# A change to a kernel

A Trainium2 kernel in Tile. Each change is traced through the code before it is run; then its result is given, and at the end why.

## The reference

~~~python
import math
import jax, jax.numpy as jnp
from jax import lax
import numpy as np
D_MODEL = 1024
BATCH = 1
SEQ = 512
DEPTH = 1
PLE_DIM = 256
D_POOL = 512
POOL_WINDOWS = (2, 4, 8, 16)
N_POOL_GROUPS = len(POOL_WINDOWS)
POOL_GROUP = D_POOL // N_POOL_GROUPS
D_ATTN = D_MODEL - D_POOL
N_HEADS = 8
HEAD_DIM = D_ATTN // N_HEADS
MOBA_BLOCK = 256
MOBA_TOPK = 3
Q_CHUNK = 32
NUM_BUCKETS = 32
MAX_DISTANCE = 128
D_FF = 2816
CONV_WIDTH = 3
EPS = 1e-6
D_IN = D_POOL + 3 * D_ATTN
kernel_name = "hybrid_pool_moba_convffn_block"
def rms_norm(x, g):
    xf = x.astype(jnp.float32)
    y = xf * lax.rsqrt(jnp.mean(xf * xf, axis=-1, keepdims=True) + EPS)
    return (y * g.astype(jnp.float32)).astype(x.dtype)
def pool_mixer(u, w_pool, pool_scale):
    B, S, _ = u.shape
    uf = u.astype(jnp.float32)
    cpad = jnp.pad(jnp.cumsum(uf, axis=1), ((0, 0), (1, 0), (0, 0)))
    pos = jnp.arange(S)
    outs = []
    for g, w in enumerate(POOL_WINDOWS):
        c_g = cpad[:, :, g * POOL_GROUP:(g + 1) * POOL_GROUP]
        lagged = jnp.pad(c_g[:, :S + 1 - w], ((0, 0), (w - 1, 0), (0, 0)))
        count = jnp.minimum(pos + 1, w).astype(jnp.float32)[None, :, None]
        mean = (c_g[:, 1:] - lagged) / count
        outs.append(mean - uf[:, :, g * POOL_GROUP:(g + 1) * POOL_GROUP])
    pooled = jnp.stack(outs, axis=2)
    mixed = jnp.einsum('bsgc,gcd->bsgd', pooled, w_pool.astype(jnp.float32))
    return (mixed.reshape(B, S, D_POOL) * pool_scale.astype(jnp.float32)).astype(u.dtype)
def rel_bucket(dist):
    n = jnp.maximum(dist, 0)
    max_exact = NUM_BUCKETS // 2
    nf = jnp.maximum(n, 1).astype(jnp.float32)
    large = max_exact + (jnp.log(nf / max_exact) / math.log(MAX_DISTANCE / max_exact)
                         * (NUM_BUCKETS - max_exact)).astype(jnp.int32)
    large = jnp.minimum(large, NUM_BUCKETS - 1)
    return jnp.where(n < max_exact, n, large)
def moba_attention(q, k, v, rel_bias):
    B, S = q.shape[0], q.shape[1]
    nb = -(-S // MOBA_BLOCK)
    s_pad = nb * MOBA_BLOCK
    pad = ((0, 0), (0, s_pad - S), (0, 0), (0, 0))
    q, k, v = [jnp.pad(t, pad).transpose(0, 2, 1, 3) for t in (q, k, v)]
    k_blk = k.reshape(B, N_HEADS, nb, MOBA_BLOCK, HEAD_DIM)
    v_blk = v.reshape(B, N_HEADS, nb, MOBA_BLOCK, HEAD_DIM)
    k_mean = jnp.mean(k_blk.astype(jnp.float32), axis=3)
    gate = jnp.einsum('bhsd,bhnd->bhsn', q.astype(jnp.float32), k_mean)
    q_blk_idx = jnp.arange(s_pad) // MOBA_BLOCK
    past = jnp.arange(nb)[None, :] < q_blk_idx[:, None]
    gate = jnp.where(past, gate, -jnp.inf)
    n_sel = min(MOBA_TOPK, nb)
    _, sel = lax.top_k(gate, n_sel)
    sel_valid = sel < q_blk_idx[:, None]
    scale = HEAD_DIM ** -0.5
    bias_t = rel_bias.astype(jnp.float32).T
    b_idx = jnp.arange(B)[:, None, None, None]
    h_idx = jnp.arange(N_HEADS)[None, :, None, None]
    key_off = jnp.arange(MOBA_BLOCK)
    n_sel_keys = n_sel * MOBA_BLOCK
    def chunk(ci):
        start = ci * Q_CHUNK
        qc = lax.dynamic_slice_in_dim(q, start, Q_CHUNK, axis=2)
        sc = lax.dynamic_slice_in_dim(sel, start, Q_CHUNK, axis=2)
        vc = lax.dynamic_slice_in_dim(sel_valid, start, Q_CHUNK, axis=2)
        t = start + jnp.arange(Q_CHUNK)
        j = start // MOBA_BLOCK
        k_sel = k_blk[b_idx, h_idx, sc]
        v_sel = v_blk[b_idx, h_idx, sc]
        key_pos = sc[..., None] * MOBA_BLOCK + key_off
        bias_sel = bias_t[h_idx[..., None], rel_bucket(t[:, None, None] - key_pos)]
        l_sel = jnp.einsum('bhqd,bhqnkd->bhqnk', qc, k_sel).astype(jnp.float32) * scale + bias_sel
        l_sel = jnp.where(vc[..., None], l_sel, -jnp.inf)
        k_own = lax.dynamic_index_in_dim(k_blk, j, axis=2, keepdims=False)
        v_own = lax.dynamic_index_in_dim(v_blk, j, axis=2, keepdims=False)
        d_own = t[:, None] - (j * MOBA_BLOCK + key_off)[None, :]
        bias_own = bias_t[:, rel_bucket(d_own)]
        l_own = jnp.einsum('bhqd,bhkd->bhqk', qc, k_own).astype(jnp.float32) * scale + bias_own
        l_own = jnp.where(d_own >= 0, l_own, -jnp.inf)
        logits = jnp.concatenate([l_sel.reshape(B, N_HEADS, Q_CHUNK, n_sel_keys), l_own], axis=-1)
        probs = jax.nn.softmax(logits, axis=-1).astype(v.dtype)
        p_sel = probs[..., :n_sel_keys].reshape(B, N_HEADS, Q_CHUNK, n_sel, MOBA_BLOCK)
        p_own = probs[..., n_sel_keys:]
        return (jnp.einsum('bhqnk,bhqnkd->bhqd', p_sel, v_sel)
                + jnp.einsum('bhqk,bhkd->bhqd', p_own, v_own))
    outs = lax.map(chunk, jnp.arange(s_pad // Q_CHUNK))
    out = outs.transpose(1, 0, 3, 2, 4).reshape(B, s_pad, N_HEADS, HEAD_DIM)[:, :S]
    return out.reshape(B, S, D_ATTN)
def conv_ffn(h, w_up, conv_w, conv_b, w_down):
    S = h.shape[1]
    gate, val = jnp.split(h @ w_up, 2, axis=-1)
    gp = jnp.pad(gate, ((0, 0), (CONV_WIDTH - 1, 0), (0, 0)))
    conv = conv_b + gp[:, 0:S] * conv_w[0]
    for kk in range(1, CONV_WIDTH):
        conv = conv + gp[:, kk:kk + S] * conv_w[kk]
    return (jax.nn.gelu(conv, approximate=True) * val) @ w_down
def setup_inputs(seed: int = 0) -> dict:
    key = jax.random.key(seed)
    ks = jax.random.split(key, 20)
    f32 = jnp.float32
    nrm = lambda k, shape, s: jax.random.normal(k, shape, f32) * s
    gain = lambda k: 1.0 + nrm(k, (DEPTH, D_MODEL), 0.05)
    return {
        "x": nrm(ks[0], (BATCH, SEQ, D_MODEL), 1.0),
        "p": nrm(ks[1], (DEPTH, BATCH, SEQ, PLE_DIM), 1.0),
        "rel_bias": nrm(ks[2], (NUM_BUCKETS, N_HEADS), 0.5),
        "g_mix_pre": gain(ks[3]),
        "g_mix_post": gain(ks[4]),
        "g_ffn_pre": gain(ks[5]),
        "g_ffn_post": gain(ks[6]),
        "w_in": nrm(ks[7], (DEPTH, D_MODEL, D_IN), D_MODEL ** -0.5),
        "w_pool": nrm(ks[8], (DEPTH, N_POOL_GROUPS, POOL_GROUP, POOL_GROUP), POOL_GROUP ** -0.5),
        "pool_scale": 1.0 + nrm(ks[9], (DEPTH, D_POOL), 0.1),
        "w_out": nrm(ks[10], (DEPTH, D_MODEL, D_MODEL), D_MODEL ** -0.5),
        "w_up": nrm(ks[11], (DEPTH, D_MODEL, 2 * D_FF), D_MODEL ** -0.5),
        "conv_w": nrm(ks[12], (DEPTH, CONV_WIDTH, D_FF), CONV_WIDTH ** -0.5),
        "conv_b": nrm(ks[13], (DEPTH, D_FF), 0.02),
        "w_down": nrm(ks[14], (DEPTH, D_FF, D_MODEL), D_FF ** -0.5),
        "w_ple": nrm(ks[15], (DEPTH, PLE_DIM, D_MODEL), PLE_DIM ** -0.5),
        "w_ple_gate": nrm(ks[16], (DEPTH, D_MODEL, D_MODEL), D_MODEL ** -0.5),
    }
def reference(x, p, rel_bias, g_mix_pre, g_mix_post, g_ffn_pre, g_ffn_post, w_in, w_pool,
              pool_scale, w_out, w_up, conv_w, conv_b, w_down, w_ple, w_ple_gate):
    B, S, _ = x.shape
    for i in range(DEPTH):
        h = rms_norm(x, g_mix_pre[i])
        proj = h @ w_in[i]
        u, q, k, v = jnp.split(proj, [D_POOL, D_POOL + D_ATTN, D_POOL + 2 * D_ATTN], axis=-1)
        y_pool = pool_mixer(u, w_pool[i], pool_scale[i])
        y_attn = moba_attention(q.reshape(B, S, N_HEADS, HEAD_DIM),
                                k.reshape(B, S, N_HEADS, HEAD_DIM),
                                v.reshape(B, S, N_HEADS, HEAD_DIM), rel_bias)
        y = jnp.concatenate([y_pool, y_attn], axis=-1) @ w_out[i]
        x = x + rms_norm(y, g_mix_post[i])
        h = rms_norm(x, g_ffn_pre[i])
        x = x + rms_norm(conv_ffn(h, w_up[i], conv_w[i], conv_b[i], w_down[i]), g_ffn_post[i])
        x = x + (p[i] @ w_ple[i]) * jax.nn.sigmoid(x @ w_ple_gate[i])
    return x
_drawn_inputs = setup_inputs
def setup_inputs(seed=0):
    import zlib
    import numpy as np
    out = dict(_drawn_inputs(seed))
    spreads = {}
    factors = {'conv_b': 5.198}
    for name, (base, spread) in spreads.items():
        noise = np.random.default_rng([zlib.crc32(name.encode()), seed]).standard_normal(out[name].shape)
        drawn = base * np.exp(spread * noise) if base else spread * noise
        out[name] = __import__('jax').numpy.asarray(drawn.astype(out[name].dtype))
    for name, factor in factors.items():
        out[name] = (out[name] * factor).astype(out[name].dtype)
    return out
~~~

## The kernel

This version passes the check below.

~~~python
import math
from contextlib import ExitStack
import numpy as np
import concourse.bass as bass
import concourse.tile as tile
from concourse import mybir
from concourse._compat import with_exitstack
from concourse.masks import make_identity
F32 = mybir.dt.float32
F32R = mybir.dt.float32r
AF = mybir.ActivationFunctionType
ALU = mybir.AluOpType
PSUM = bass.MemoryType.PSUM
DRAM = bass.MemoryType.DRAM
P = 128
S = 512
D = 1024
NT = S // P
KD = D // P
PLE = 256
H = 8
DH = 64
FF = 2816
NF = FF // P
EPS = 1e-6
VW = 640
MASKED = 3.0e38
GELU_C = math.sqrt(2.0 / math.pi)
GELU_A = 0.044715
class _Weights:
    RAW, PAIRS = 2, 6
    def __init__(self, nc, pool):
        self.nc, self.pool = nc, pool
        self.chunks, self.raw, self.pairs = [], {}, {}
        self.loaded = self.split = self.used = 0
    def cols(self, w, col):
        self.chunks.append((w[:, col:col + 256].rearrange("(k p) c -> p k c", p=P), 2))
    def rows(self, w, k0, n, col, width):
        src = w[k0 * P:(k0 + n) * P, col:col + width]
        self.chunks.append((src.rearrange("(k p) c -> p k c", p=P), 1))
    def load(self):
        c = self.loaded
        src, _ = self.chunks[c]
        raw = self.pool.tile([P, 2048], F32, tag="raw", name=f"raw{c}", bufs=self.RAW)
        self.raw[c] = raw.rearrange("p (a b) -> p a b", a=src.shape[1])
        self.nc.sync.dma_start(self.raw[c], src)
        self.loaded += 1
    def ahead(self, n):
        while self.split < min(self.used + n, 2 * len(self.chunks)):
            c, s = divmod(self.split, 2)
            while self.loaded <= c:
                self.load()
            raw, axis = self.raw[c], self.chunks[c][1]
            half = raw.shape[axis] // 2
            part = slice(s * half, (s + 1) * half)
            view = raw[:, part, :] if axis == 1 else raw[:, :, part]
            pair = []
            for kind in "hl":
                t = self.pool.tile([P, 1024], F32R, tag="w" + kind, name=f"w{kind}{self.split}", bufs=self.PAIRS)
                pair.append(t.rearrange("p (a b) -> p a b", a=view.shape[1]))
            self.nc.scalar.copy(pair[0], view)
            self.nc.vector.tensor_sub(pair[1], view, pair[0].bitcast(F32))
            self.pairs[self.split] = pair
            self.split += 1
            if s == 1:
                del self.raw[c]
                while self.loaded < min(c + 1 + self.RAW, len(self.chunks)):
                    self.load()
    def take(self):
        self.ahead(1)
        self.used += 1
        return self.pairs.pop(self.used - 1)
@with_exitstack
def hybrid_layer(ctx, tc, x, p, rel_bias, g_mix_pre, g_mix_post, g_ffn_pre, g_ffn_post, w_in, w_pool,
                 pool_scale, w_out, w_up, conv_w, conv_b, w_down, w_ple, w_ple_gate, onehot, out):
    nc = tc.nc
    act, dve, pool, pe, sp = nc.scalar, nc.vector, nc.gpsimd, nc.tensor, nc.sync
    const = ctx.enter_context(tc.tile_pool(name="const", bufs=1))
    small = ctx.enter_context(tc.tile_pool(name="small", bufs=6))
    keep = ctx.enter_context(tc.tile_pool(name="keep", bufs=1))
    wts = ctx.enter_context(tc.tile_pool(name="wts", bufs=1))
    psum = ctx.enter_context(tc.tile_pool(name="psum", bufs=1, space=PSUM))
    dram = ctx.enter_context(tc.tile_pool(name="dram", bufs=1, space=DRAM))
    banks = {"mm": 2, "s": 3, "pt": 3}
    def bank(name, tag="mm"):
        return psum.tile([P, 512], F32, tag=tag, name=name, bufs=banks[tag])
    W = _Weights(nc, wts)
    for k0 in (0, 4):
        W.rows(w_in, k0, 4, 1536, 512)
    W.cols(w_in, 512)
    W.cols(w_in, 1024)
    W.cols(w_in, 0)
    W.cols(w_in, 768)
    W.cols(w_in, 1280)
    W.cols(w_in, 256)
    for n in range(2):
        for k0 in (0, 4):
            W.rows(w_out, k0, 4, 512 * n, 512)
    W.rows(w_ple, 0, 2, 0, D)
    for fb in range(NF // 2):
        W.cols(w_up, 256 * fb)
        W.cols(w_up, FF + 256 * fb)
    for _ in range(2):
        for fb in range(NF // 2):
            W.rows(w_down, 2 * fb, 2, 0, D)
    for n in range(2):
        for k0 in (0, 4):
            W.rows(w_ple_gate, k0, 4, 512 * n, 512)
    def mm3(o, st, mv, first, last):
        pe.matmul(o, st[1], mv[0], start=first, stop=False)
        pe.matmul(o, st[0], mv[1], start=False, stop=False)
        pe.matmul(o, st[0], mv[0], start=False, stop=last)
    def split(pair, src):
        act.copy(pair[0], src)
        dve.tensor_sub(pair[1], src, pair[0].bitcast(F32))
    ident = const.tile([P, P], F32, name="ident")
    make_identity(nc, ident)
    mhalf = const.tile([P, 1], F32, name="mhalf")
    pool.memset(mhalf, -0.5)
    def gains(pl, g, name):
        t = pl.tile([P, D], F32, name=name)
        sp.dma_start(t, bass.AP(tensor=g.tensor, offset=g.offset, ap=[[0, P], [1, D]]))
        return t
    def mean_square(src, junk, name):
        ms = small.tile([P, 1], F32, tag="ms", name=name)
        act.activation(junk, src, AF.Square, scale=D ** -0.5, accum_out=ms)
        return ms
    def rstd_of(ms, name, add=EPS):
        r = small.tile([P, 1], F32, tag="rstd", name=name)
        pool.tensor_scalar(r, ms, add, None, op0=ALU.add)
        pool.tensor_tensor(out=r, in0=r, in1=mhalf, op=ALU.pow)
        return r
    hT = [keep.tile([P, NT, KD, P], F32R, name=f"hT{i}") for i in range(2)]
    def put_transposed(t, src, tag):
        for c in range(2):
            ps = bank(f"tr{t}_{c}", tag)
            for k in range(4):
                pe.transpose(ps[:, k * P:(k + 1) * P], src[:, (4 * c + k) * P:(4 * c + k + 1) * P], ident)
            split([q[:, t, 4 * c:4 * c + 4] for q in hT], ps.rearrange("p (k q) -> p k q", k=4))
    def h_moving(k, half=None):
        part = slice(0, NT) if half is None else slice(2 * half, 2 * half + 2)
        return [q[:, part, k, :] for q in hT]
    def h_stationary(t, k):
        return [q[:, t, k, :] for q in hT]
    def token_product(o, t, subs, ks, first, last, st):
        for k in ks:
            mm3(o, st(t, k), [q[:, k % 2, :] for q in subs[k // 2]], first and k == ks[0], last and k == ks[-1])
    ph1 = ExitStack()
    yt_pool = ph1.enter_context(tc.tile_pool(name="yt", bufs=1, side="right"))
    yT = [yt_pool.tile([P, KD, S], F32R, name=f"yT{i}") for i in range(2)]
    at = ExitStack()
    ap_ = at.enter_context(tc.tile_pool(name="attn", bufs=1, reuse_waits="tile"))
    V = ap_.tile([P, NT, S], F32, name="V")
    T = ap_.tile([P, H, S], F32, name="T")
    early_ctx = ExitStack()
    early = early_ctx.enter_context(tc.tile_pool(name="early", bufs=1))
    xs = []
    for t in range(NT):
        xt = early.tile([P, D], F32, tag="x", name=f"xa{t}", bufs=4)
        sp.dma_start(xt, x[t * P:(t + 1) * P, :])
        xs.append(xt)
        if t == 0:
            g_pre = gains(early, g_mix_pre, "g_mix_pre")
        if t < 2:
            W.load()
    oh = early.tile([32, VW], F32, name="oh")
    sp.dma_start(oh, onehot)
    rb = early.tile([32, H], F32, name="rb")
    sp.dma_start(rb, rel_bias)
    vsub = []
    for t in range(NT):
        hn = early.tile([P, D], F32, tag="hn", name=f"hn{t}", bufs=2)
        ms = mean_square(xs[t], hn, f"msx{t}")
        dve.tensor_mul(xs[t], xs[t], g_pre)
        r = rstd_of(ms, f"rx{t}")
        dve.tensor_scalar_mul(hn, xs[t], r)
        put_transposed(t, hn, "pt")
        if t == 0:
            vsub = [W.take() for _ in range(4)]
        ps = bank(f"v{t}")
        token_product(ps, t, vsub, range(KD), True, True, h_stationary)
        if t == NT - 1:
            W.ahead(2)
        act.copy(V[:, t, :], ps)
    vb = early.tile([H, VW], F32, name="vb")
    for c in range(2):
        ps = bank(f"vb{c}", "s")
        pe.matmul(ps[:H, :VW // 2], rb, oh[:, c * VW // 2:(c + 1) * VW // 2], start=True, stop=True)
        act.mul(vb[:, c * VW // 2:(c + 1) * VW // 2], ps[:H, :VW // 2], -1.0)
    dve.memset(vb[:, S:], MASKED)
    scr = dram.tile([H, P, VW], F32, name="scr")
    sp.dma_start(scr, vb[:, None, :].to_broadcast([H, P, VW]))
    sp.dma_start(T, bass.AP(tensor=scr.tensor, offset=scr.offset + 127, ap=[[VW - 1, P], [P * VW, H], [1, S]]))
    early_ctx.close()
    ap2 = at.enter_context(tc.tile_pool(name="attn2", bufs=1, reuse_waits="tile"))
    wpool = ap2.tile([P, 4, P], F32, name="wpool")
    sp.dma_start(wpool, w_pool.rearrange("g c d -> c g d"))
    wp = [ap2.tile([P, 4, P], F32R, name=f"wp{i}") for i in range(2)]
    pscale = ap2.tile([P, 4], F32, name="pscale")
    with nc.allow_non_contiguous_dma(reason="512 values"):
        sp.dma_start(pscale, pool_scale.rearrange("(g p) -> p g", p=P))
    inv_count = ap2.tile([P, 16], F32, name="inv_count")
    pool.iota(inv_count, pattern=[[1, 16]], base=1, channel_multiplier=0, allow_small_or_imprecise_dtypes=True)
    dve.reciprocal(inv_count, inv_count)
    ub = [ap2.tile([P, 16 + S], F32, name=f"u{i}") for i in range(3)]
    for u in ub:
        pool.memset(u[:, :16], 0.0)
    def project(name, tag="mm"):
        w = W.take()
        ps = bank(name, tag)
        for k in range(KD):
            mm3(ps, [q[:, k, :] for q in w], h_moving(k), k == 0, k == KD - 1)
        W.ahead(3)
        return ps
    qT, kT, L, M_, PT, O_, Osb = {}, {}, {}, {}, {}, {}, {}
    def query(hp):
        ps = project(f"q{hp}")
        qT[hp] = ap2.tile([P, S], F32, tag="qT", name=f"qT{hp}", bufs=2)
        act.mul(qT[hp], ps, -(DH ** -0.5))
    def key(hp):
        ps = project(f"k{hp}")
        kT[hp] = ap2.tile([P, S], F32, tag="kT", name=f"kT{hp}", bufs=2)
        act.copy(kT[hp], ps)
    place = {3: (0, 0, 0), 2: (1, 0, 512), 0: (1, 384, 896), 1: (2, 0, 1024)}
    def scores(h):
        hp, e = divmod(h, 2)
        rows = slice(e * DH, (e + 1) * DH)
        bk = [bank(f"s{h}_{b}", "s") for b in range(3)]
        for i, (b, c, _) in place.items():
            n = (i + 1) * P
            pe.matmul(bk[b][:, c:c + n], qT[hp][rows, i * P:n], kT[hp][rows, :n], start=True, stop=True)
        L[h] = ap2.tile([P, 1280], F32, tag="L", name=f"L{h}", bufs=2)
        M_[h] = small.tile([P, 12], F32, tag="m", name=f"m{h}", bufs=3)
        for i, (b, c, o) in place.items():
            n = (i + 1) * P
            l = L[h][:, o:o + n]
            dve.tensor_tensor_reduce(out=l, in0=bk[b][:, c:c + n], in1=T[:, h, S - n:], scale=1.0, scalar=MASKED,
                                     op0=ALU.add, op1=ALU.min, accum_out=M_[h][:, i:i + 1])
            act.activation(l, l, AF.Exp, bias=M_[h][:, i:i + 1], scale=-1.0, accum_out=M_[h][:, 4 + i:5 + i])
        dve.reciprocal(M_[h][:, 8:], M_[h][:, 4:8])
    def transposes(h):
        bk = [bank(f"pt{h}_{b}", "pt") for b in range(3)]
        PT[h] = ap2.tile([P, 1280], F32, tag="PT", name=f"PT{h}", bufs=2)
        for b, n in enumerate((512, 512, 256)):
            for j in range(0, n, P):
                pe.transpose(bk[b][:, j:j + P], L[h][:, b * 512 + j:b * 512 + j + P], ident)
            (dve.tensor_copy if b == 1 else act.copy)(PT[h][:, b * 512:b * 512 + n], bk[b][:, :n])
        O_[h] = bk[2][:, 256:]
    def values(h):
        hp, e = divmod(h, 2)
        if e == 0:
            Osb[hp] = ap2.tile([P, NT, P], F32, tag="O", name=f"O{hp}", bufs=2)
        for i in range(NT):
            o = place[i][2]
            for j in range(i + 1):
                pe.matmul(O_[h][:, i * DH:(i + 1) * DH], PT[h][:, o + j * P:o + (j + 1) * P],
                          V[:, j, h * DH:(h + 1) * DH], start=j == 0, stop=j == i)
        dve.tensor_mul(Osb[hp][:, :, e * DH:(e + 1) * DH], O_[h].rearrange("p (i d) -> p i d", i=NT),
                       M_[h][:, 8:, None].to_broadcast([P, NT, DH]))
    def heads_out(hp):
        ps = bank(f"ot{hp}")
        for i in range(NT):
            pe.transpose(ps[:, i * P:(i + 1) * P], Osb[hp][:, i, :], ident)
        split([q[:, 4 + hp, :] for q in yT], ps)
    pooled = {}
    def pool_in(g):
        w = 2 << g
        ps = project(f"u{g}")
        act.copy(ub[0][:, 16:], ps)
        src = ub[0]
        for lvl in range(g + 1):
            nxt = ub[1 + lvl % 2]
            pool.tensor_tensor(out=nxt[:, 16:], in0=src[:, 16:], in1=src[:, 16 - (1 << lvl):16 + S - (1 << lvl)],
                               op=ALU.add)
            src = nxt
        pool.tensor_tensor(out=src[:, 16:16 + w], in0=src[:, 16:16 + w], in1=inv_count[:, :w], op=ALU.mult)
        pool.tensor_scalar(src[:, 16 + w:], src[:, 16 + w:], 1.0 / w, None, op0=ALU.mult)
        pool.tensor_tensor(out=src[:, 16:], in0=src[:, 16:], in1=ub[0][:, 16:], op=ALU.subtract)
        pooled[g] = [ap2.tile([P, S], F32R, tag=f"p{i}", name=f"p{i}_{g}", bufs=1) for i in range(2)]
        split(pooled[g], src[:, 16:])
    def pool_out(g):
        mp = bank(f"mix{g}")
        mm3(mp, [q[:, g, :] for q in wp], pooled[g], True, True)
        act.mul(yT[0][:, g, :], mp, pscale[:, g:g + 1])
        dve.scalar_tensor_tensor(yT[1][:, g, :], mp, pscale[:, g:g + 1], yT[0][:, g, :].bitcast(F32),
                                 op0=ALU.mult, op1=ALU.subtract)
    def y_stationary(t, k):
        return [q[:, k, t * P:(t + 1) * P] for q in yT]
    yb = {}
    part = (4, 5, 6, 0, 1, 2)
    query(0)
    query(1)
    key(0)
    split(wp, wpool)
    scores(0)
    key(1)
    fills = {0: [lambda: pool_in(0)], 1: [lambda: pool_in(1), lambda: pool_out(0)],
             2: [lambda: query(2), lambda: pool_out(1)], 3: [lambda: query(3), lambda: key(2)],
             4: [lambda: key(3)], 5: [lambda: pool_in(2)], 6: [lambda: pool_in(3), lambda: pool_out(2)]}
    for h in range(H):
        for f in fills.get(h, ()):
            f()
        if h < H - 1:
            transposes(h)
            scores(h + 1)
            values(h)
            if h % 2:
                heads_out(h // 2)
    wo = []
    def out_part(t, n, ks, first, last):
        if first:
            yb[t, n] = bank(f"y{t}_{n}", "mm" if t < 2 else "s")
        token_product(yb[t, n], t, wo, ks, first, last, y_stationary)
    wo = [W.take() for _ in range(4)]
    out_part(0, 0, part, True, False)
    transposes(H - 1)
    out_part(1, 0, part, True, False)
    values(H - 1)
    out_part(2, 0, part, True, False)
    ot = bank("ot3", "pt")
    for i in range(NT):
        pe.transpose(ot[:, i * P:(i + 1) * P], Osb[3][:, i, :], ident)
    split([q[:, 7, :] for q in yT], ot)
    mp = bank("mix3", "pt")
    mm3(mp, [q[:, 3, :] for q in wp], pooled[3], True, True)
    act.mul(yT[0][:, 3, :], mp, pscale[:, 3:4])
    dve.scalar_tensor_tensor(yT[1][:, 3, :], mp, pscale[:, 3:4], yT[0][:, 3, :].bitcast(F32),
                             op0=ALU.mult, op1=ALU.subtract)
    out_part(3, 0, part, True, False)
    at.close()
    res = ctx.enter_context(tc.tile_pool(name="res", bufs=1, reuse_waits="tile"))
    X = [res.tile([P, D], F32, name=f"x{t}") for t in range(NT)]
    E = res.tile([P, NT, D], F32, name="ple")
    op_ = ph1.enter_context(tc.tile_pool(name="outp", bufs=1, side="right", reuse_waits="tile"))
    g_post = gains(op_, g_mix_post, "g_mix_post")
    g_pre = gains(op_, g_ffn_pre, "g_ffn_pre")
    for t in range(NT):
        sp.dma_start(X[t], x[t * P:(t + 1) * P, :])
    pin = op_.tile([P, NT, PLE], F32, name="pin")
    sp.dma_start(pin, p.rearrange("(t q) c -> q t c", q=P))
    pT = [op_.tile([P, 2, S], F32R, name=f"pT{i}") for i in range(2)]
    ya = [op_.tile([P, D], F32, tag="ya", name=f"ya{t}", bufs=4) for t in range(NT)]
    s0 = []
    for t in range(NT):
        out_part(t, 0, (3, 7), False, True)
        junk = op_.tile([P, D], F32, tag="hn", name=f"junk{t}", bufs=2)
        ms = mean_square(yb[t, 0], junk[:, :512], f"msy{t}_0")
        s = op_.tile([P, 1], F32, tag="s0", name=f"s0_{t}", bufs=NT)
        pool.tensor_scalar(s, ms, EPS, None, op0=ALU.add)
        s0.append(s)
        dve.tensor_mul(ya[t][:, :512], yb[t, 0], g_post[:, :512])
        W.ahead(2)
    def second_norm(t):
        hn = op_.tile([P, D], F32, tag="hn", name=f"h2n{t}", bufs=2)
        ms = mean_square(yb[t, 1], hn[:, :512], f"msy{t}_1")
        dve.tensor_mul(ya[t][:, 512:], yb[t, 1], g_post[:, 512:])
        r = rstd_of(ms, f"ry{t}", s0[t])
        dve.scalar_tensor_tensor(X[t], ya[t], r, X[t], op0=ALU.mult, op1=ALU.add)
        ms = mean_square(X[t], hn, f"msh{t}")
        dve.tensor_mul(ya[t], X[t], g_pre)
        r = rstd_of(ms, f"rh{t}")
        dve.tensor_scalar_mul(hn, ya[t], r)
        return hn
    hn = [None] * NT
    wo = [W.take() for _ in range(4)]
    for t in range(NT):
        out_part(t, 1, range(KD), True, True)
        if t > 1:
            put_transposed(t - 2, hn[t - 2], "pt")
        hn[t] = second_norm(t)
        if t == 0:
            for k in range(2):
                ps = bank(f"trp{k}", "pt")
                for q in range(NT):
                    pe.transpose(ps[:, q * P:(q + 1) * P], pin[:, q, k * P:(k + 1) * P], ident)
                split([q[:, k, :] for q in pT], ps)
    we = [W.take() for _ in range(2)]
    W.ahead(4)
    def embedding(t, n):
        ps = bank(f"e{t}_{n}", "mm" if n else "pt")
        for k in range(2):
            mm3(ps, [q[:, k, t * P:(t + 1) * P] for q in pT], [q[:, 0, n * 512:(n + 1) * 512] for q in we[k]],
                k == 0, k == 1)
        act.copy(E[:, t, n * 512:(n + 1) * 512], ps)
    embedding(0, 0)
    embedding(0, 1)
    put_transposed(2, hn[2], "pt")
    for t in range(1, NT):
        embedding(t, 0)
        embedding(t, 1)
    put_transposed(3, hn[3], "pt")
    ph1.close()
    late = ExitStack()
    lp = late.enter_context(tc.tile_pool(name="late", bufs=1, reuse_waits="tile"))
    M = lp.tile([P, NF, S], F32, name="M")
    cw = lp.tile([P, 4, NF], F32, name="cw")
    with nc.allow_non_contiguous_dma(reason="11k values, once"):
        sp.dma_start(cw[:, :3, :], conv_w.rearrange("w (f p) -> p w f", p=P))
        sp.dma_start(cw[:, 3, :], conv_b.rearrange("(f p) -> p f", p=P))
    cp_ctx = ExitStack()
    cp = cp_ctx.enter_context(tc.tile_pool(name="conv", bufs=3, side="right", reuse_waits="tile"))
    c_ = {}
    def gate_post(f, pg):
        c0 = cp.tile([P, S], F32, tag="c0", name=f"c0_{f}")
        act.activation(c0, pg, AF.Identity, bias=cw[:, 3, f:f + 1], scale=cw[:, 2, f:f + 1])
        dve.scalar_tensor_tensor(c0[:, 1:], pg[:, :S - 1], cw[:, 1, f:f + 1], c0[:, 1:], op0=ALU.mult, op1=ALU.add)
        dve.scalar_tensor_tensor(c0[:, 2:], pg[:, :S - 2], cw[:, 0, f:f + 1], c0[:, 2:], op0=ALU.mult, op1=ALU.add)
        sq = cp.tile([P, S], F32, tag="sq", name=f"sq_{f}")
        act.square(sq, c0)
        dve.tensor_scalar(sq, sq, GELU_A * GELU_C, GELU_C, op0=ALU.mult, op1=ALU.add)
        dve.tensor_mul(sq, sq, c0)
        act.activation(sq, sq, AF.Tanh)
        dve.scalar_tensor_tensor(c0, sq, 1.0, c0, op0=ALU.add, op1=ALU.mult)
        c_[f] = c0
    def value_post(f, pv):
        dve.scalar_tensor_tensor(M[:, f, :], c_.pop(f), 0.5, pv, op0=ALU.mult, op1=ALU.mult)
    tags = ("mm", "s", "mm", "s", "s")
    u = 0
    for fb in range(NF // 2):
        for post in (gate_post, value_post):
            for f in (2 * fb, 2 * fb + 1):
                post(f, project(f"{post.__name__[:4]}{f}", tags[u % 5]))
                u += 1
    cp_ctx.close()
    dn_ctx = ExitStack()
    dp = dn_ctx.enter_context(tc.tile_pool(name="down", bufs=2, side="right", reuse_waits="tile"))
    g_post = gains(dp, g_ffn_post, "g_ffn_post")
    m_ = {}
    def m_split(i):
        if i < 2 * NF and i not in m_:
            pair, f = divmod(i, NF)
            m_[i] = [dp.tile([P, 2 * P], F32R, tag=f"m{c}", name=f"m{c}_{i}", bufs=4) for c in "hl"]
            split(m_[i], M[:, f, 2 * pair * P:2 * (pair + 1) * P])
    def third_norm(t, acc):
        z = dp.tile([P, D], F32, tag="z", name=f"z{t}")
        ms = [mean_square(acc[n], z[:, n * 512:(n + 1) * 512], f"msd{t}_{n}") for n in range(2)]
        yield
        s = small.tile([P, 1], F32, tag="s1", name=f"s1_{t}")
        pool.tensor_scalar(s, ms[0], EPS, None, op0=ALU.add)
        r = rstd_of(ms[1], f"rd{t}", s)
        for n in range(2):
            dve.tensor_mul(z[:, n * 512:(n + 1) * 512], acc[n], g_post[:, n * 512:(n + 1) * 512])
            yield
        dve.scalar_tensor_tensor(X[t], z, r, X[t], op0=ALU.mult, op1=ALU.add)
        yield
        put_transposed(t, X[t], "mm")
        yield
    def steps(gens):
        for g in gens:
            yield from g
    todo = iter(())
    for pair in range(2):
        t0 = 2 * pair
        tg = ("mm", "mm", "s", "s") if pair == 0 else ("s", "pt", "pt", "pt")
        acc = [[bank(f"d{t0 + a}_{n}", tg[2 * a + n]) for n in range(2)] for a in range(2)]
        for f in range(NF):
            i = pair * NF + f
            for c in range(3):
                m_split(i + c)
            w = W.take()
            m = m_.pop(i)
            m_[i] = None
            for a in range(2):
                for n in range(2):
                    mm3(acc[a][n], [q[:, a * P:(a + 1) * P] for q in m], [q[:, 0, n * 512:(n + 1) * 512] for q in w],
                        f == 0, f == NF - 1)
            W.ahead(4)
            next(todo, None)
        todo = steps([third_norm(t0 + a, acc[a]) for a in range(2)])
    gp = dn_ctx.enter_context(tc.tile_pool(name="gatep", bufs=3, side="right", reuse_waits="tile"))
    for n in range(2):
        cols = slice(n * 512, (n + 1) * 512)
        wq = [W.take() for _ in range(4)]
        for t in range(NT):
            ps = bank(f"g{t}_{n}", "s" if t % 2 else "mm")
            token_product(ps, t, wq, range(KD), True, True, h_stationary)
            if n == 0 and t == 0:
                for _ in todo:
                    pass
            if t == NT - 1:
                W.ahead(2)
            sg = gp.tile([P, 512], F32, tag="sg", name=f"sg{t}_{n}")
            act.activation(sg, ps, AF.Sigmoid)
            dve.tensor_mul(sg, sg, E[:, t, cols])
            dve.tensor_add(sg, sg, X[t][:, cols])
            sp.dma_start(out[t * P:(t + 1) * P, cols], sg)
    dn_ctx.close()
    late.close()
def _bias_onehot():
    n = np.arange(S - 1, -1, -1)
    nf = np.maximum(n, 1).astype(np.float32)
    large = 16 + (np.log(nf / np.float32(16)) / np.float32(math.log(8.0)) * np.float32(16)).astype(np.int32)
    bucket = np.where(n < 16, n, np.minimum(large, 31))
    oh = np.zeros((32, VW), np.float32)
    oh[bucket, np.arange(S)] = 1.0
    return oh
_INS = ["x", "p", "rel_bias", "g_mix_pre", "g_mix_post", "g_ffn_pre", "g_ffn_post", "w_in", "w_pool",
        "pool_scale", "w_out", "w_up", "conv_w", "conv_b", "w_down", "w_ple", "w_ple_gate"]
_LEAD = {"x": 1, "p": 2, "rel_bias": 0}
def kernel(**inputs):
    import concourse.bacc as bacc
    from concourse.bass_utils import run_bass_kernel_spmd
    nc = bacc.Bacc("TRN2", target_bir_lowering=False, num_devices=1)
    arrays, args = {}, []
    def add(name, a):
        arrays[f"in_{name}"] = a
        args.append(nc.dram_tensor(f"in_{name}", a.shape, mybir.dt.from_np(a.dtype), kind="ExternalInput").ap())
    for name in _INS:
        a = np.ascontiguousarray(inputs[name])
        add(name, a.reshape(a.shape[_LEAD.get(name, 1):]))
    add("onehot", _bias_onehot())
    out = nc.dram_tensor("out", (S, D), F32, kind="ExternalOutput").ap()
    with tile.TileContext(nc) as tc:
        hybrid_layer(tc, *args, out)
    r = run_bass_kernel_spmd(nc, [arrays], core_ids=[0])
    return r.results[0]["out"].reshape(1, S, D)
~~~

## The check

Each version is built for the chip and then run in the instruction-level simulator with its race detector on. The run must end, and the outputs must be finite and agree with the reference within bounds. A version can fail by a data race, a semaphore race, a deadlock, NaN or inf, wrong values, a read of memory that it has not written, or a refusal by the build. The simulator fills memory that was never written with NaN and refuses most reads of bytes that still belong to an earlier tile. Tile gives a tile its slot at its first write; tiles of one tag take their slots in the order in which the code first writes them, while other ready work may be reordered; a deadlock over slots is found when the kernel is built.

## Change 1, to the kernel above

~~~diff
--- before.py
+++ after.py
@@ -38,12 +38,18 @@
     def rows(self, w, k0, n, col, width):
         src = w[k0 * P:(k0 + n) * P, col:col + width]
         self.chunks.append((src.rearrange("(k p) c -> p k c", p=P), 1))
-    def load(self):
+    def load(self, between=None):
         c = self.loaded
         src, _ = self.chunks[c]
         raw = self.pool.tile([P, 2048], F32, tag="raw", name=f"raw{c}", bufs=self.RAW)
         self.raw[c] = raw.rearrange("p (a b) -> p a b", a=src.shape[1])
-        self.nc.sync.dma_start(self.raw[c], src)
+        n = 2 if c < 2 else 1
+        step = src.shape[1] // n
+        for i in range(n):
+            part = slice(i * step, (i + 1) * step)
+            self.nc.sync.dma_start(self.raw[c][:, part, :], src[:, part, :])
+            if between is not None:
+                between(i)
         self.loaded += 1
     def ahead(self, n):
         while self.split < min(self.used + n, 2 * len(self.chunks)):
@@ -154,34 +160,61 @@
     T = ap_.tile([P, H, S], F32, name="T")
     early_ctx = ExitStack()
     early = early_ctx.enter_context(tc.tile_pool(name="early", bufs=1))
-    xs = []
-    for t in range(NT):
-        xt = early.tile([P, D], F32, tag="x", name=f"xa{t}", bufs=4)
-        sp.dma_start(xt, x[t * P:(t + 1) * P, :])
-        xs.append(xt)
-        if t == 0:
-            g_pre = gains(early, g_mix_pre, "g_mix_pre")
-        if t < 2:
-            W.load()
+    ones = early.tile([1, P], F32, name="ones")
+    pool.memset(ones, 1.0)
+    g_row = early.tile([1, D], F32, name="g_row")
+    xs = [early.tile([P, D], F32, name=f"xa{t}") for t in range(NT)]
+    def load_x(t):
+        sp.dma_start(xs[t], x[t * P:(t + 1) * P, :])
+    load_x(0)
+    act.dma_start(g_row, bass.AP(tensor=g_mix_pre.tensor, offset=g_mix_pre.offset, ap=[[0, 1], [1, D]]))
+    W.load(lambda i: load_x(1) if i == 1 else None)
+    W.load(lambda i: load_x(2) if i == 1 else None)
+    load_x(3)
     oh = early.tile([32, VW], F32, name="oh")
     sp.dma_start(oh, onehot)
     rb = early.tile([32, H], F32, name="rb")
     sp.dma_start(rb, rel_bias)
+    g_ps = [bank(f"g_pre{c}", "s") for c in range(2)]
+    for c in range(2):
+        pe.matmul(g_ps[c], ones, g_row[:, c * 512:(c + 1) * 512], start=True, stop=True)
+    hn = {}
+    def first_norm(t):
+        hn[t] = early.tile([P, D], F32, tag="hn", name=f"hn{t}", bufs=2)
+        ms = mean_square(xs[t], hn[t], f"msx{t}")
+        for c in range(2):
+            part = xs[t][:, c * 512:(c + 1) * 512]
+            dve.tensor_mul(part, part, g_ps[c])
+        r = rstd_of(ms, f"rx{t}")
+        dve.tensor_scalar_mul(hn[t], xs[t], r)
+    vps = {}
+    def value_part(t, ks, first, last):
+        if first:
+            vps[t] = bank(f"v{t}")
+        token_product(vps[t], t, vsub, ks, first, last, h_stationary)
     vsub = []
-    for t in range(NT):
-        hn = early.tile([P, D], F32, tag="hn", name=f"hn{t}", bufs=2)
-        ms = mean_square(xs[t], hn, f"msx{t}")
-        dve.tensor_mul(xs[t], xs[t], g_pre)
-        r = rstd_of(ms, f"rx{t}")
-        dve.tensor_scalar_mul(hn, xs[t], r)
-        put_transposed(t, hn, "pt")
-        if t == 0:
-            vsub = [W.take() for _ in range(4)]
-        ps = bank(f"v{t}")
-        token_product(ps, t, vsub, range(KD), True, True, h_stationary)
-        if t == NT - 1:
-            W.ahead(2)
-        act.copy(V[:, t, :], ps)
+    first_norm(0)
+    W.ahead(1)
+    put_transposed(0, hn[0], "pt")
+    first_norm(1)
+    vsub += [W.take() for _ in range(2)]
+    value_part(0, range(4), True, False)
+    put_transposed(1, hn[1], "pt")
+    vsub += [W.take() for _ in range(2)]
+    first_norm(2)
+    value_part(0, range(4, KD), False, True)
+    put_transposed(2, hn[2], "pt")
+    first_norm(3)
+    value_part(1, range(KD), True, True)
+    act.copy(V[:, 0, :], vps[0])
+    put_transposed(3, hn[3], "pt")
+    W.ahead(2)
+    value_part(2, range(KD), True, True)
+    act.copy(V[:, 1, :], vps[1])
+    value_part(3, range(KD), True, True)
+    act.copy(V[:, 2, :], vps[2])
+    W.ahead(2)
+    act.copy(V[:, 3, :], vps[3])
     vb = early.tile([H, VW], F32, name="vb")
     for c in range(2):
         ps = bank(f"vb{c}", "s")
@@ -276,10 +309,13 @@
         pool.tensor_tensor(out=src[:, 16:16 + w], in0=src[:, 16:16 + w], in1=inv_count[:, :w], op=ALU.mult)
         pool.tensor_scalar(src[:, 16 + w:], src[:, 16 + w:], 1.0 / w, None, op0=ALU.mult)
         pool.tensor_tensor(out=src[:, 16:], in0=src[:, 16:], in1=ub[0][:, 16:], op=ALU.subtract)
+        pooled[g] = src[:, 16:]
+    def pool_mid(g):
+        src = pooled[g]
         pooled[g] = [ap2.tile([P, S], F32R, tag=f"p{i}", name=f"p{i}_{g}", bufs=1) for i in range(2)]
-        split(pooled[g], src[:, 16:])
-    def pool_out(g):
-        mp = bank(f"mix{g}")
+        split(pooled[g], src)
+    def pool_out(g, tag="mm"):
+        mp = bank(f"mix{g}", tag)
         mm3(mp, [q[:, g, :] for q in wp], pooled[g], True, True)
         act.mul(yT[0][:, g, :], mp, pscale[:, g:g + 1])
         dve.scalar_tensor_tensor(yT[1][:, g, :], mp, pscale[:, g:g + 1], yT[0][:, g, :].bitcast(F32),
@@ -287,23 +323,29 @@
     def y_stationary(t, k):
         return [q[:, k, t * P:(t + 1) * P] for q in yT]
     yb = {}
-    part = (4, 5, 6, 0, 1, 2)
+    part = (4, 5, 0, 1, 6)
     query(0)
     query(1)
     key(0)
     split(wp, wpool)
     scores(0)
     key(1)
-    fills = {0: [lambda: pool_in(0)], 1: [lambda: pool_in(1), lambda: pool_out(0)],
-             2: [lambda: query(2), lambda: pool_out(1)], 3: [lambda: query(3), lambda: key(2)],
-             4: [lambda: key(3)], 5: [lambda: pool_in(2)], 6: [lambda: pool_in(3), lambda: pool_out(2)]}
+    fills = {0: [lambda: pool_in(0)], 1: [lambda: pool_in(1)], 2: [lambda: query(2)],
+             3: [lambda: query(3), lambda: key(2)], 4: [lambda: key(3)], 5: [lambda: pool_in(2)],
+             6: [lambda: pool_in(3)]}
+    after = {1: lambda: pool_mid(0), 2: lambda: pool_mid(1), 6: lambda: pool_mid(2)}
+    later = {2: lambda: pool_out(0), 3: lambda: pool_out(1)}
     for h in range(H):
+        if h in later:
+            later[h]()
         for f in fills.get(h, ()):
             f()
         if h < H - 1:
             transposes(h)
             scores(h + 1)
             values(h)
+            if h in after:
+                after[h]()
             if h % 2:
                 heads_out(h // 2)
     wo = []
@@ -314,18 +356,16 @@
     wo = [W.take() for _ in range(4)]
     out_part(0, 0, part, True, False)
     transposes(H - 1)
+    pool_out(2, "pt")
     out_part(1, 0, part, True, False)
     values(H - 1)
+    pool_mid(3)
     out_part(2, 0, part, True, False)
     ot = bank("ot3", "pt")
     for i in range(NT):
         pe.transpose(ot[:, i * P:(i + 1) * P], Osb[3][:, i, :], ident)
     split([q[:, 7, :] for q in yT], ot)
-    mp = bank("mix3", "pt")
-    mm3(mp, [q[:, 3, :] for q in wp], pooled[3], True, True)
-    act.mul(yT[0][:, 3, :], mp, pscale[:, 3:4])
-    dve.scalar_tensor_tensor(yT[1][:, 3, :], mp, pscale[:, 3:4], yT[0][:, 3, :].bitcast(F32),
-                             op0=ALU.mult, op1=ALU.subtract)
+    pool_out(3, "pt")
     out_part(3, 0, part, True, False)
     at.close()
     res = ctx.enter_context(tc.tile_pool(name="res", bufs=1, reuse_waits="tile"))
@@ -342,7 +382,7 @@
     ya = [op_.tile([P, D], F32, tag="ya", name=f"ya{t}", bufs=4) for t in range(NT)]
     s0 = []
     for t in range(NT):
-        out_part(t, 0, (3, 7), False, True)
+        out_part(t, 0, (2, 3, 7), False, True)
         junk = op_.tile([P, D], F32, tag="hn", name=f"junk{t}", bufs=2)
         ms = mean_square(yb[t, 0], junk[:, :512], f"msy{t}_0")
         s = op_.tile([P, 1], F32, tag="s0", name=f"s0_{t}", bufs=NT)
~~~

### Trace

1. Hunks in order.
   - `load` gains `between`. Chunks 0 and 1 go in by two DMAs each. Tag `raw`, 2 slots.
   - The early phase: `g_pre` (broadcast by DMA) is replaced by `ones`, `g_row` and two PSUM tiles of tag `s`. `xs` become four named tiles. The norm and value products are interleaved over tags `hn` (2), `pt` (3), `mm` (2) and `wh`/`wl` (6).
   - `pool_in` loses its split. `pooled[g]` becomes a view of `src`, and the new `pool_mid` does the split into tags `p0`/`p1` (1 slot each). `pool_out` takes a tag.
   - `part` becomes `(4, 5, 0, 1, 6)`. `fills` is thinned; `after` and `later` are added.
   - The tail calls `pool_out(2, "pt")`, `pool_mid(3)` and `pool_out(3, "pt")`. The final `out_part` uses `(2, 3, 7)`.

2. `load`. For chunk 0 the view is [128, 4, 512], so `n = 2`, `step = 2`, and parts 0:2 and 2:4 cover the tile. For chunks from 2 on `n = 1` and the part is the whole axis. The callback loads x at `i == 1` only, so `load_x(1)` and `load_x(2)` each run once. `ahead` calls `self.load()` with `between=None`. Every raw byte read by a split has a writer.

3. Gains by matmul. `ones` is [1, 128], `g_row` half is [1, 512], and the output is [128, 512] fp32, exactly one 2 KiB bank. `ones` is written by `pool.memset` and `g_row` by `act.dma_start`, a plain copy that the Trainium skill's DMA page allows from ACT. `dve.tensor_mul(part, part, g_ps[c])` has one PSUM input, within the limit on the PSUM page. The inner name `part` is local to `first_norm`. The operands are legal.

4. Could tag `s` (3 slots) jam? First writes go `g_pre0`, `g_pre1`, `vb0`, `vb1`, then `scores(0)`. `vb1` needs a slot that `g_pre0`, `g_pre1` or `vb0` has left; the last reader of `g_pre0` is `first_norm(3)`, written earlier. No cycle there.

5. Tag `hn`, 2 slots. `hn2` is first written in `first_norm(2)`, after `put_transposed(0, ...)` has read `hn0`. `hn3` comes after `put_transposed(1, ...)`. In tag `mm`, `v2` needs `v0`, whose reader `act.copy(V[:, 0, :], vps[0])` precedes `value_part(2, ...)`. `v3` needs `v1`, copied just before `value_part(3, ...)`. All readers precede the reuse.

6. Weight pairs. `W.ahead(1)` makes pair 0. The first two takes give pairs 0 and 1, and `value_part(0, range(4), True, False)` indexes `subs[0]` and `subs[1]`, so the short list is enough. The next two takes give pairs 2 and 3. `W.ahead(2)` with `used = 4` makes pairs 4 and 5, filling six slots; the second `W.ahead(2)` does nothing. Pairs 6 and 7 arise in `query(0)`, after `value_part(3, ...)` has read pairs 0 and 1. The group for `v0` opens with `start` at k=0 and closes with `stop` at k=7, in a bank of its own. Consistent.

7. Space. The early pool trades a 4 KiB `g_pre` for a 4 KiB `g_row` plus a 512-byte `ones`. It closes before `attn2` opens, and `attn2` holds more (two `L` and two `PT` buffers alone are 20 KiB). Growth is small.

8. `pool_in` and `pool_mid`. The new line is `pooled[g] = src[:, 16:]`, a view of a `ub` buffer, not a copy. There are three fixed buffers, `ub[0]`, `ub[1]`, `ub[2]`, and the level rule is `nxt = ub[1 + lvl % 2]`. By hand:
   - g=0: lvl 0 writes `ub[1]`; the result is in `ub[1]`.
   - g=1: lvl 0 writes `ub[1]`, lvl 1 writes `ub[2]`; the result is in `ub[2]`.
   - g=2: `ub[1]`, `ub[2]`, `ub[1]`; the result is in `ub[1]`.
   - g=3: `ub[1]`, `ub[2]`, `ub[1]`, `ub[2]`; the result is in `ub[2]`.
   The question is whether another `pool_in` runs between a `pool_in(g)` and its `pool_mid(g)`.

9. The loop at h=0: `fills[0]` runs `pool_in(0)`, leaving group 0 in `ub[1]`. `after` has no key 0. At h=1: `fills[1]` runs `pool_in(1)` first. Its lvl 0 executes `pool.tensor_tensor(out=nxt[:, 16:], ...)` with `nxt = ub[1]`, writing u1[s] + u1[s-1] over all 512 columns. Only after `values(1)` does `after[1]` run `pool_mid(0)`, whose `split(pooled[g], src)` reads `ub[1][:, 16:]`. Tile orders accesses by code order, so this read is ordered behind the overwrite and returns group 1's two-term sum. Group 0's result is gone. The earlier code split inside `pool_in`, before the next group could touch `ub[1]`.

10. h=2: `pool_mid(1)` reads `ub[2]`; no `pool_in` runs between, so group 1 is right. h=5 runs `pool_in(2)`, with its result in `ub[1]`. h=6 runs `pool_in(3)` from `fills[6]`, which writes `ub[1]` at lvl 0 and lvl 2, and then `after[6]` runs `pool_mid(2)` from `ub[1]`. That reads group 3's eight-term partial sum. Group 2 is lost as well. `pool_mid(3)` reads `ub[2]` after no further `pool_in` and is right.

11. Is the result finite and far off? `ub[1]` holds written fp32 sums, so there is no NaN and no unwritten read. Group 0 should be mean minus u0; it becomes an undivided sum of other channels. Half of the 512 pooled channels are wrong by order one, and they flow through `pool_out`, `w_out` and the residual into every output row.

12. Does anything stop the run earlier? Tags `p0`/`p1` have one slot. Splits come at h=1, h=2, h=6 and the tail; `pool_out(0)` at the start of h=2, `pool_out(1)` at h=3, and `pool_out(2, "pt")` before `pool_mid(3)` each read before the next first write. In tag `pt` the order is pt7_0..2, mix2, ot3, mix3. Ahead of mix2, pt7_0 and pt7_1 are copied out already; ahead of ot3 and mix3, mix2 is read in `pool_out(2, "pt")` and pt7_2, which holds `O_[7]`, is read in `values(7)` earlier. No cycle.

13. The k split. `(4, 5, 0, 1, 6)` and `(2, 3, 7)` cover 0 to 7 once. yT rows 0, 1 and 4 to 6 are written before the first use: `heads_out(2)` at h=5, `pool_out(1)` at h=3. Rows 2, 3 and 7 are written before the later call. Sound.

14. Weighing. Build, slots, banks and operands all close. The one certain fault is the `ub[1]` view kept across the next `pool_in`, at h=1 and again at h=6. It happens on every schedule, since it is in code order and synchronised, so it is no race. The forecast is a run that ends with finite but wrong outputs.

Verdict before the run: it gives wrong values (chance of passing: 3 in 100).

### Result

The version gave wrong values.

~~~text
output 0 (1, 512, 1024): relative error 8.889e-01 (under 2e-2 is asked for); farthest at (0, 313, 373): 3.853848457336426 for -4.3427815437316895
~~~

## Trying a fix

Steps 9 and 10 found it: `pool_mid(0)` and `pool_mid(2)` read `ub[1]` after the next `pool_in` has rewritten it. Two wrong pooled groups give the relative error 8.889e-01 against 2e-2, farthest at (0, 313, 373). Both splits must precede that rewrite.

~~~diff
--- before.py
+++ after.py
@@ -334,5 +334,5 @@
              3: [lambda: query(3), lambda: key(2)], 4: [lambda: key(3)], 5: [lambda: pool_in(2)],
              6: [lambda: pool_in(3)]}
-    after = {1: lambda: pool_mid(0), 2: lambda: pool_mid(1), 6: lambda: pool_mid(2)}
+    after = {0: lambda: pool_mid(0), 2: lambda: pool_mid(1), 5: lambda: pool_mid(2)}
     later = {2: lambda: pool_out(0), 3: lambda: pool_out(1)}
     for h in range(H):
~~~

Each `pool_mid` now reads its view before another `pool_in` is written, still after the head's `values`, so the split stays deferred. Tags `p0` and `p1` keep one slot: `pool_out(0)` precedes `pool_mid(1)` at h=2, `pool_out(1)` precedes `pool_mid(2)` at h=5, and `pool_out(2, "pt")` precedes `pool_mid(3)`. No space is added. What remains is a second fault hidden behind the wrong values; none is seen in the early products or the k split. Chance of passing: 93 in 100.

The patched version passed the check.

The pass confirms that the view of `ub[1]` was the fault, and the patch cures it, though it was not run on a chip. It gives up part of the delay: the splits of groups 0 and 2 come one head earlier. "Both splits must precede that rewrite" holds only while the results stay in `ub[1]`. The pass covers the other hunks together; none was tested alone.

## Why change 1 failed

A view handed on as a result holds that result only until the next write to its bytes in program order. The line `nxt = ub[1 + lvl % 2]` makes every `pool_in` write `ub[1]` at level 0. In the first kernel `split(pooled[g], src[:, 16:])` stood at the end of `pool_in`, ahead of the next group's write. The wrong order is the program's own, so a chip would compute the same wrong sums.

The trace in hindsight. Steps 8 to 10 decided it: the `ub` walk by group, then h=1 and h=6. Step 11's half also recounts: two groups of 128 make 256 of 512 channels. Step 9's level-0 sum and step 10's eight-term sum hold.

The first result settles that the build accepted the version and that the run ended, so the doubts over tags `s`, `hn`, `mm` and `pt` and over the operands of the gains product brought no earlier failure. Step 7 rested on a partial space sum; the build bears it out. The patched version passed with those lines unchanged, so no second fault showed behind the first.

To carry over. When a consumer is moved out of the function that filled a shared buffer, and the result is handed on as a view, list every call between producer and consumer and check which of them writes the bytes under that view.
